# A change to a kernel

A Trainium2 kernel in Tile. Each change is traced through the code before it is run; then its result is given, and at the end why.

## The inputs

From the reference program:

~~~python
D_MODEL = 1024
BATCH = 1
SEQ = 512
DEPTH = 2
GRID_W = 64
CTX_LEN = 256
EPS = 1e-6
N_Q_HEADS = 8
N_KV_HEADS = 2
HEAD_DIM = 64
Q_PER_KV = N_Q_HEADS // N_KV_HEADS
ATTN_WIDTH = N_Q_HEADS * HEAD_DIM
KV_WIDTH = N_KV_HEADS * HEAD_DIM
Q_BLOCK = 128
ROPE_THETA = 10000.0
POOL_WINDOWS = (2, 4, 8, 16)
POOL_GROUP = 128
POOL_WIDTH = POOL_GROUP * len(POOL_WINDOWS)
SG_GROUPS = 4
SG_GROUP_WIDTH = 128
SG_CHUNK = 128
SG_WIDTH = SG_GROUPS * SG_GROUP_WIDTH
CONV_WIDTH = 512
CONV_K = 3
EVEN_IN = ATTN_WIDTH + 2 * KV_WIDTH + POOL_WIDTH
ODD_IN = 2 * SG_WIDTH + 3 * CONV_WIDTH
MIX_WIDTH = ATTN_WIDTH + POOL_WIDTH
N_GROUPS = 4
EXPERTS_PER_GROUP = 4
N_EXPERTS = N_GROUPS * EXPERTS_PER_GROUP
TOP_K = 2
D_EXPERT = 256
kernel_name = 'hybrid_diffusion_attn_pool_sgmlp_conv_hmoe'
~~~

The reference program's inputs, by name, type and shape:

~~~text
x: float32 [1, 512, 1024]
c: float32 [1, 1024]
ctx: float32 [1, 256, 1024]
c_ctx: float32 [1024]
mod_w: float32 [2, 1024, 6144]
mod_b: float32 [2, 6144]
norm1_g: float32 [2, 1024]
norm2_g: float32 [2, 1024]
even_w_in: float32 [1, 1024, 1280]
q_gain: float32 [1, 64]
k_gain: float32 [1, 64]
pool_w: float32 [1, 4, 128, 128]
pool_scale: float32 [1, 512]
even_w_out: float32 [1, 1024, 1024]
odd_w_in: float32 [1, 1024, 2560]
sg_gain: float32 [1, 4, 128]
sg_w: float32 [1, 4, 128, 128]
sg_b: float32 [1, 4, 128]
conv_w: float32 [1, 3, 1, 512]
odd_w_out: float32 [1, 1024, 1024]
router_g_w: float32 [2, 1024, 4]
router_g_b: float32 [2, 4]
router_e_w: float32 [2, 1024, 16]
router_e_b: float32 [2, 16]
w_gate: float32 [2, 16, 1024, 256]
w_up: float32 [2, 16, 1024, 256]
w_down: float32 [2, 16, 256, 1024]
~~~

## The kernel

This version passes the check below. Parts that the changes do not touch are left out, as marked.

~~~python
from contextlib import ExitStack
import numpy as np
import concourse.bass as bass
import concourse.bacc as bacc
import concourse.tile as tile
from concourse import mybir
from concourse.bass_utils import run_bass_kernel_spmd
F32 = mybir.dt.float32
F32R = mybir.dt.float32r
BF16 = mybir.dt.bfloat16
I32 = mybir.dt.int32
AF = mybir.ActivationFunctionType
# ... lines 13 to 16 left out
D = 1024
SEQ = 512
# ... lines 19 to 25 left out
NE = 16
DE = 256
# ... lines 28 to 31 left out
HALF = D // 2
ORD = [4 * (u % 4) + u // 4 for u in range(NE)]
# ... lines 34 to 43 left out
V_COLS, V_N = _layout([("c", 16), ("n1", 16), ("psc", 4), ("sgg", 4), ("cw", 12),
                       ("qg", 64), ("qgs", 64), ("kg", 64), ("kgs", 64), ("rb", 40),
                       ("bsh", 16), ("bsc", 16)])
def shape_constants():
    a = np.zeros((128, C_N), np.float32)
# ... lines 49 to 57 left out
    pos = np.arange(SEQ)
    rows = (pos // 64).astype(np.float32)[:, None] * inv
    cols = (pos % 64).astype(np.float32)[:, None] * inv
# ... lines 61 to 64 left out
    e = np.zeros((4, 16), np.float32)
    t = np.arange(SEQ)
    for g, w in enumerate(WINS):
        lo = np.clip(t - w // 2, 0, SEQ)
        hi = np.clip(t + w - w // 2, 0, SEQ)
        ic = (1.0 / (hi - lo)).astype(np.float32)
# ... lines 71 to 74 left out
    js = np.zeros((128, 2, 2), np.float32)
# ... lines 76 to 79 left out
    jr = np.zeros((128, 4), np.float32)
# ... lines 81 to 84 left out
def small_vectors(i):
    a = np.zeros((128, V_N), np.float32)
# ... lines 87 to 102 left out
    put("rb", np.concatenate([np.asarray(i["router_g_b"]), np.asarray(i["router_e_b"])], 1).reshape(1, 40))
    return a
def lay_out(i):
# ... lines 106 to 114 left out
    n2 = np.zeros((2, 64, 512), np.float32)
# ... lines 116 to 133 left out
    out["rw"] = rw.reshape(2, KT, 128, 20).transpose(0, 2, 1, 3).reshape(2, 128, KT * 20)
    gu = np.stack([f["w_gate"], f["w_up"]], 3)
    gu = gu.reshape(2, NE, 2, 4, 128, 2, 2, DE // 2).transpose(0, 1, 2, 4, 3, 6, 5, 7)
    out["wgu"] = np.ascontiguousarray(gu).reshape(2 * NE * 2 * 128, 4 * 2 * DE)
    wd = f["w_down"].reshape(2, NE, 2, 128, D).transpose(0, 1, 3, 2, 4)
# ... lines 139 to 145 stand in the diff
GATE = 13
YS, GB = 3, 8
AHD, LAG = 1, 1
TK = (13, 14, 15, 17, 18, 19, 21, 22, 23, 25, 26, 27, 29, 30, 31, 33, 34, 36)
FN, FD = 4, 7
# ... lines 151 to 153 left out
class Builder:
    def __init__(self, tc, ins, out):
        self.tc, self.nc, self.i, self.out = tc, tc.nc, ins, out
        self.fillers = []
        self.nraw = 0
# ... lines 159 to 162 left out
    def C(self, name, lo=0, hi=None):
        o, n = C_COLS[name]
        if o < C_FIRST:
            return self.cst0[:, o + lo:o + (n if hi is None else hi)]
        o -= C_FIRST
        return self.cst[:, o + lo:o + (n if hi is None else hi)]
    def V(self, name, lo=0, hi=None):
        o, n = V_COLS[name]
        return self.vec[:, o + lo:o + (n if hi is None else hi)]
    def pool(self, es, name, bufs=1, **kw):
        return es.enter_context(self.tc.tile_pool(name=name, bufs=bufs, reuse_waits="tile", **kw))
    def build(self):
        tc = self.tc
        with ExitStack() as es:
            self.k = self.pool(es, "const")
            self.dr = es.enter_context(tc.tile_pool(name="dram", bufs=1, space=bass.MemoryType.DRAM))
            self.rawp = self.pool(es, "raw", bufs=RAW1)
            self.wsp = self.pool(es, "wsp", bufs=3)
# ... lines 181 to 185 left out
    def layer(self, l):
        with ExitStack() as mx:
# ... lines 188 to 191 left out
            with es:
                self.raw2 = self.pool(es, f"raw2_{l}", bufs=RAW2, side="right")
# ... lines 194 to 199 left out
    def fill_with(self, gen):
        self.fillers.append(gen)
    def fill(self, n=1):
        while n > 0 and self.fillers:
            try:
                next(self.fillers[0])
                n -= 1
            except StopIteration:
                self.fillers.pop(0)
    def tick(self):
        self.fill(TK.count(self.ticks))
        self.ticks += 1
    def fill_all(self):
        self.fill(1 << 30)
    def raw(self, src, pool=None):
        t = (pool or self.rawp).tile([128, 2048], F32, name="raw")
# ... lines 216 to 222 stand in the diff
                t = self.raw(src, p)
# ... lines 224 to 247 stand in the diff
        nc.scalar.copy(hi, src)
        nc.vector.tensor_tensor(lo, src, hi.bitcast(F32), op=ALU.subtract)
    def rsqrt_steps(self, out, ss, n):
        v = self.nc.vector
        m = out.shape[1]
# ... lines 253 to 255 left out
        yield v.tensor_scalar(h, ss, 0.5 / n, 0.5 * EPS, op0=ALU.mult, op1=ALU.add).ins
        yield v.tensor_scalar(y.bitcast(I32), h.bitcast(I32), -0.5, float(0x5F3759DF - (1 << 22) - (1 << 31)),
                              op0=ALU.mult, op1=ALU.add).ins
        for it in range(3):
            if m == 1:
                yield v.scalar_tensor_tensor(t, y, h, y, op0=ALU.mult, op1=ALU.mult).ins
            else:
                yield v.tensor_tensor(t, y, y, op=ALU.mult).ins
                yield v.tensor_tensor(t, t, h, op=ALU.mult).ins
            yield v.scalar_tensor_tensor(out if it == 2 else y, t, 1.5, y, op0=ALU.subtract, op1=ALU.mult).ins
    def in_turn(self):
        prev = []
        def link(ins):
            if prev:
                self.tc.add_manual_dep(ins, prev[-1].name,
                                       mybir.DependencyInfo(mybir.DependencyClass.NoSync, mybir.DependencyReason.DATA),
                                       reason="in_turn")
            prev.append(ins)
        return link
    def in_turn_with(self, ins, before):
        self.tc.add_manual_dep(ins, before.name,
                               mybir.DependencyInfo(mybir.DependencyClass.NoSync, mybir.DependencyReason.DATA),
                               reason="in turn")
    def rsqrt(self, out, ss, n):
        for ins in self.rsqrt_steps(out, ss, n):
            pass
        return ins
    def setup(self):
# ... lines 284 to 291 left out
        self.x_load = [nc.sync.dma_start(self.h[:, t], xv[:, t]).ins for t in range(NT)]
# ... lines 293 to 297 left out
        nc.scalar.activation(self.sc, self.V("c"), AF.Silu)
# ... lines 299 to 303 left out
        self.recI = k.tile([128, NT, 2], BF16, name="recI")
        for t in range(NT):
            nc.gpsimd.memset(self.recI[:, t, 0:1], 256.0 * t - OOB)
        self.oob = k.tile([128, 5], BF16, name="oob")
        nc.gpsimd.memset(self.oob, 0.0)
# ... lines 309 to 314 stand in the diff
    def table(self, func):
        t = self.sm.tile([128, 1], F32, name="tbl", bufs=1)
        self.nc.scalar.activation(t, self.ident[:, 0:1], func)
    def warm(self, n, after=None, sync=False, out=None):
        kind = mybir.DependencyClass.Sync if sync else mybir.DependencyClass.NoSync
        for _ in range(n):
            m = self.nc.tensor.matmul(self.ada if out is None else out, self.ones_b, self.ones_b[:, None, :].to_broadcast([128, 4, 128]),
                                      start=True, stop=True).ins
            if after is not None:
                self.tc.add_manual_dep(m, after.name, mybir.DependencyInfo(kind, mybir.DependencyReason.DATA),
                                       reason="clock")
                after = None
# ... lines 327 to 340 left out
    def front_end(self, l, fq):
# ... lines 342 to 344 left out
        nc.scalar.copy(row, self.ada[:, :256])
# ... lines 346 to 356 left out
    def ahead(self, loads, n=2):
        got = []
        for j in range(len(loads) + n):
            if j < len(loads):
                got.append(loads[j]())
            if j >= n:
                yield j - n, got[j - n]
    def adaln_front(self, l):
        loads = [lambda n=n: self.raw(self.i["modw"][l, 0, n]) for n in range(8)]
        for n, w in self.ahead(loads):
# ... lines 367 to 369 left out
            yield
    def adaln_back(self, l):
# ... lines 372 to 374 left out
        for n, w in self.ahead(loads):
# ... lines 376 to 386 left out
            yield
    def router_parts(self, l, row, j0):
# ... lines 389 to 403 left out
        nc.vector.tensor_tensor(self.cb[l], ps, self.V("rb", 20 * l, 20 * l + 20), op=ALU.add)
    def adaln_back_dve(self, l):
        nc = self.nc
        scv = self.sc.rearrange("p (k m) -> p k m", m=2)
        steps = [(G, hf, kp) for G in (1, 2) for hf in range(2) for kp in range(4)]
        def load(G, hf, kp):
            src = self.i["modw"][l, G, 2 * kp:2 * kp + 2, :, hf * 1024:(hf + 1) * 1024]
            return self.raw(src.rearrange("k p n -> p k n")).rearrange("p (k n) -> p k n", k=2)
        def finish(G, hf, acc):
            for j in range(2):
                r = 32 * (2 * hf + j)
                nc.tensor.matmul(self.ada[r:r + 1], self.C("iota", 1, 2), acc[:, j * 512:(j + 1) * 512],
                                 start=True, stop=True, tile_position=(0, r))
            if hf == 0:
                nc.gpsimd.dma_start(self.modb.rearrange("(j r) n -> j r n", r=32)[:, 0], self.i["modb"][l, G - 1])
            if hf:
# ... lines 420 to 425 left out
        for n, w in self.ahead([lambda a=a: load(*a) for a in steps], AHD):
            G, hf, kp = steps[n]
            if kp == 0:
                acc = self.ad.tile([128, 1024], F32, name="acc", bufs=2)
            for k in range(2):
                s = scv[:, 2 * kp + k, 0:1]
                if kp == k == 0:
                    nc.scalar.activation(acc, w[:, k], AF.Copy, scale=s)
                else:
                    nc.vector.scalar_tensor_tensor(acc, w[:, k], s, acc, op0=ALU.mult, op1=ALU.add)
            if kp == 3:
                late.append((n + LAG, (G, hf, acc)))
            if late and late[0][0] <= n:
                finish(*late.pop(0)[1])
            yield
        for _ in range(LAG):
            yield
        while late:
            finish(*late.pop(0)[1])
    def back_end(self, l, G, n2=None):
        nc = self.nc
        row = self.ad.tile([128, 512], F32, name="row", bufs=2 if n2 is None else 1)
        nc.vector.tensor_tensor(row, self.ada, self.modb, op=ALU.add)
        if G == 2:
            if n2 is None:
# ... lines 451 to 458 left out
    def bcast(self, nm, pool, eng=None):
        t = pool.tile([128, D], F32, name="bc_" + nm)
        G, j = {"g1": (0, 0), "sh2": (0, 2), "s2": (1, 0)}[nm]
        src = self.rowd[self.l, G:G + 1, j:j + 2].rearrange("a j n -> a (j n)")
        (eng or self.nc.gpsimd).dma_start(t, src.to_broadcast([128, D]))
        self.bc[nm] = t
    def row_ss(self, s, pool, nm="junk", bufs=1):
        ss = self.sm.tile([128, 1], F32, name="ss", bufs=4)
        junk = pool.tile([128, D], BF16, name=nm, bufs=bufs)
        self.last_sq = self.nc.scalar.activation(junk, s, AF.Square, accum_out=ss).ins
# ... lines 469 to 473 left out
    def normed(self, srcs, pool):
        ss = [self.row_ss(s, pool) for s in srcs]
        rs = [self.sm.tile([128, 1], F32, name="rstd", bufs=4) for _ in srcs]
# ... lines 477 to 479 left out
        for _ in range(4):
            link(next(steps[0]))
        for t in range(len(srcs)):
            for _ in range(4):
                link(next(steps[t]))
                if t + 1 < len(srcs):
                    link(next(steps[t + 1]))
            xn = pool.tile([128, D], F32, name="xn", bufs=len(srcs))
            link(self.nc.vector.tensor_scalar(xn, srcs[t], rs[t], None, op0=ALU.mult).ins)
            outs.append(xn)
        return outs
    def mod_T(self, xns, l, m, hi, lo, kt, ps, tmp, act=False, after=None):
# ... lines 492 to 496 left out
        a = nc.scalar.activation(hi[:, kt, :], ps, AF.Identity, bias=b, scale=s).ins
        if after is not None:
            self.in_turn_with(a, after)
        full = tmp.tile([128, n], F32, name="full")
        if act:
            nc.scalar.activation(full, ps, AF.Identity, bias=b, scale=s)
        else:
            nc.vector.tensor_scalar(full, ps, s, b, op0=ALU.mult, op1=ALU.add)
        nc.vector.tensor_tensor(lo[:, kt, :], full, hi[:, kt, :].bitcast(F32), op=ALU.subtract)
# ... lines 506 to 510 left out
    def chunks(self, w, nk):
        for c in range(2):
            yield from self.chunk(w, c, nk)
# ... lines 514 to 518 left out
    def dense_tok(self, raws, aT, pp, toks=range(NT)):
# ... lines 520 to 529 left out
    def dense_feat(self, raws, aT, pp):
        outs = [pp.tile([128, 512], F32, name="acc", bufs=self.nacc) for _ in range(4)]
# ... lines 532 to 549 left out
    def even_mixer(self):
        nc, tc, i = self.nc, self.tc, self.i
        with ExitStack() as es:
# ... lines 553 to 558 left out
            with ExitStack() as e1:
# ... lines 560 to 566 left out
                with ExitStack() as e2:
# ... lines 568 to 626 left out
                    def pproj(c, c2):
                        for k4, h, l in self.chunk(wp[c], c2, 4):
                            kt = 4 * c + k4
# ... lines 630 to 642 left out
                    for t in range(2):
                        r = self.row_rstd(cx[:, t], Q, "rp_s", 2)
                        nc.scalar.activation(cx[:, t], cx[:, t], AF.Copy, scale=r)
# ... lines 646 to 657 left out
                    next(rc)
                    rq = self.rope_q(qsb, qtab, qT, pp, Q)
                    next(rq)
                    pproj(1, 0)
                    self.fill(2)
                    next(rk, None)
                    rc.send((None, Q))
                    next(rc, None)
                    for _ in range(4):
                        next(rq)
                    pproj(1, 1)
                    self.fill(2)
                    for _ in rq:
                        pass
                    pT = []
                    for g in range(4):
                        if g % 2 == 0:
                            pt = self.rawp.tile([128, 2048], F32, name="raw")
                            nc.gpsimd.memset(pt, 0.0)
                        o = (g % 2) * PL
                        nc.scalar.copy(pt[:, o + 8:o + 8 + SEQ], ps[g])
                        pT.append((pt[:, o:o + PL], pt[:, 2 * PL:2 * PL + PL]))
# ... lines 680 to 695 left out
    def rope_q(self, qsb, tab, qT, pp, T):
# ... lines 697 to 704 left out
        yield
        for t in range(NT):
# ... lines 707 to 710 left out
            st = self.wsp.tile([128, 1024], F32R, name="wh").rearrange("p (h a d) -> p h a d", h=NH, a=2)
            self.split_to(st[:, :, 0], st[:, :, 1], t2[:, 0])
            yield
            if t % 2 == 0:
                two = pp.tile([128, NT, 256], F32, name="kvp").rearrange("p (a b) n -> p a (b n)", a=2)
            for g in range(2):
# ... lines 717 to 720 left out
                nc.vector.tensor_copy(q, ps) if g else nc.scalar.copy(q, ps)
            yield
    def rope_kv(self, kv, nt, kc0, kT, vst, pp, K):
# ... lines 724 to 734 left out
        tab, T = yield
        if tab is None:
# ... lines 737 to 741 left out
        yield
        for t0 in range(0, nt, 2):
            st = self.wsp.tile([128, 1024], F32R, name="wl").rearrange("p (t h q a d) -> p t h q a d", t=2, h=2, q=2, a=2)
            xt = x[:, t0:t0 + 2]
            for dd in range(2):
                nc.scalar.copy(st[:, :, :, 0, dd], xt)
                nc.vector.tensor_tensor(st[:, :, :, 1, dd], xt, st[:, :, :, 0, dd].bitcast(F32), op=ALU.subtract)
            for t in range(2):
# ... lines 750 to 754 left out
                nc.scalar.copy(kT[:, :, :, kc * 128:(kc + 1) * 128], ps)
    def attn(self, qT, kT, vst, pT):
        nc = self.nc
        with ExitStack() as e1:
            pp = self.opp = self.pool(self.mx, "at_ps", space=PSUM)
            S = self.pool(e1, "at_s", bufs=2)
            st = {}
            def scores(h, t):
                sp = pp.tile([128, 1024], F32, name="sp", bufs=2)
                kv = h // 4
                for a, b in ((0, 512), (512, NKEY)):
                    for p in range(2):
                        nc.tensor.matmul(sp[:, a:b], qT[:, h, t * 128:(t + 1) * 128], kT[:, kv, p, a:b],
                                         start=(p == 0), stop=(p == 1))
                mx = self.sm.tile([128, 1], F32, name="mx", bufs=4)
                st["last"] = nc.vector.tensor_reduce(mx, sp[:, :NKEY], axis=AX.X, op=ALU.max).ins
                nb = self.sm.tile([128, 1], F32, name="nb", bufs=4)
                nc.vector.tensor_scalar(nb, mx, -0.125, None, op0=ALU.mult)
                pe = S.tile([128, NKEY], F32, name="pe")
                if t % 2 == 0:
                    st["sm", h, t // 2] = self.sm.tile([128, 2], F32, name="psum", bufs=4)
                nc.scalar.activation(pe, sp[:, :NKEY], AF.Exp, bias=nb, scale=0.125,
                                     accum_out=st["sm", h, t // 2][:, t % 2:t % 2 + 1])
                st["pe", h, t] = pe
            def transp(h, t):
                pe = st.pop(("pe", h, t))
                if t % 2 == 0:
                    st["p", h, t // 2] = tuple(S.tile([128, NKC, 256], F32R, name=n) for n in ("ph", "pl"))
                ph, pl = st["p", h, t // 2]
                ts = slice((t % 2) * 128, (t % 2) * 128 + 128)
                for a in range(2):
# ... lines 786 to 790 left out
                    self.split_to(ph[:, cs, ts], pl[:, cs, ts], tp)
            def values(h, tt):
                kv = h // 4
                ph, pl = st.pop(("p", h, tt))
# ... lines 795 to 798 left out
                os = S.tile([128, 256], F32, name="os")
                nc.scalar.copy(os, po[:, :256])
                ri = self.sm.tile([128, 2], F32, name="ri", bufs=4)
                nc.vector.reciprocal(ri, st.pop(("sm", h, tt)))
# ... lines 803 to 805 left out
                if h % 2 == 0:
                    st["otm"] = S.tile([128, 2, 2, HD], F32, name="otm")
                otm = st["otm"]
                nc.vector.tensor_tensor(otm[:, :, h % 2], ov, ri[:, :, None].to_broadcast([128, 2, HD]), op=ALU.mult)
                if h % 2:
# ... lines 811 to 813 left out
                    ts = slice(tt * 256, (tt + 1) * 256)
                    self.split_to(self.mixhead[:, 0, h // 2, ts], self.mixhead[:, 1, h // 2, ts], p3)
            its = [(h, 2 * tt + t2) for tt in range(2) for h in range(NH) for t2 in range(2)]
            n = len(its)
            for j in range(n + 3):
# ... lines 819 to 828 left out
                if j == 15:
                    poolw = self.wsp.tile([128, 1024], F32, name="wl")
# ... lines 831 to 834 left out
    def pooling(self, g, pT, poolw, pp, after):
# ... lines 836 to 845 left out
        with self.tc.issue_after(after):
            o = 8 - w // 2
            ed = self.sm.tile([128, 2, 8], F32, name="ed")
            for e, a in ((0, 0), (1, SEQ - 8)):
                nc.vector.tensor_tensor(ed[:, e], cur[:, o + a:o + a + 8], inv[:, g, 8 * e:8 * e + 8], op=ALU.mult)
                nc.vector.tensor_tensor(ed[:, e], ed[:, e], p[:, 8 + a:16 + a], op=ALU.subtract)
            d = p[:, 8:8 + SEQ]
            nc.vector.scalar_tensor_tensor(d, cur[:, o:o + SEQ], 1.0 / w, d, op0=ALU.mult, op1=ALU.subtract)
# ... lines 854 to 858 left out
        nc.scalar.activation(self.mixpool[:, 0, g], ps, AF.Copy, scale=s)
        nc.vector.scalar_tensor_tensor(self.mixpool[:, 1, g], ps, s, self.mixpool[:, 0, g].bitcast(F32),
                                       op0=ALU.mult, op1=ALU.subtract)
    def odd_mixer(self):
        nc, tc, i = self.nc, self.tc, self.i
        with ExitStack() as e1:
# ... lines 865 to 869 left out
            nc.gpsimd.memset(self.modb, 0.0)
            self.fill_with(self.adaln_back_dve(1))
            self.nacc = 5
            pp = self.pool(e1, "od_ps", space=PSUM)
            B = self.pool(e1, "od_b")
# ... lines 875 to 881 stand in the diff
                xns = self.normed([self.h[:, t] for t in range(NT)], N)
                for kt in range(KT):
                    self.mod_T(xns, 1, 0, xh, xl, kt, pp.tile([128, 512], F32, name="tr", bufs=2), N)
            T = self.pool(e1, "od_t")
            aT = (xh, xl)
            with tc.issue_after(self.last_sq):
                self.table(AF.Exp)
            sgw = T.tile([128, 512], F32, name="sgw")
            sgbt = T.tile([128, 512], F32, name="sgb")
            with tc.issue_after(self.last_sq):
# ... lines 892 to 897 stand in the diff
                nc.scalar.activation(sq, vs[t], AF.Square)
                nc.vector.tensor_reduce(ss[:, 4 * t:4 * t + 4], sq.rearrange("p (g c) -> p g c", g=4), axis=AX.X, op=ALU.add)
            r = self.sm.tile([128, 16], F32, name="vrs")
            self.rsqrt(r, ss, 128)
            vn = []
            for t in range(NT):
# ... lines 904 to 906 left out
                vn.append(v)
# ... lines 908 to 919 left out
            for g in range(4):
                nc.scalar.copy(z[:, g, 1:1 + SEQ], hs[g])
# ... lines 922 to 926 left out
            for g in range(4):
                zc = T.tile([128, SEQ], F32, name="zc", bufs=2)
                nc.scalar.activation(zc, z[:, g, 0:SEQ], AF.Copy, scale=cw[:, 0, g:g + 1])
# ... lines 930 to 940 left out
    def op_acc(self):
        t = self.opp.tile([128, 1024], F32, name="sp", bufs=2)
        return [t[:, 0:512], t[:, 512:1024]]
    def op_load(self, wname, half):
        ws = {c: self.raw(self.i[wname][half, c]) for c in (1, 0)}
        return [lambda c=c, c2=c2: [(4 * c + k, h, lo) for k, h, lo in self.chunk(ws[c], c2, 4)] for c, c2 in self.ORDER]
    def op_proj(self, outs, ch, toks, kfirst, klast):
        for kt, h, lo in ch:
            m = (self.mixhead if kt < 4 else self.mixpool)[:, :, kt % 4]
            for t in toks:
                sl = slice(t * 128, (t + 1) * 128)
                self.mm3(outs[t], m[:, 0, sl], m[:, 1, sl], h, lo, kt == kfirst, kt == klast)
# ... lines 953 to 956 left out
    def out_proj(self, wname, l):
        nc, tc = self.nc, self.tc
        R = self.R
        self.td = self.dr.tile([2 * SEQ, HALF], F32, name=f"td{l}")
        self.acc = self.out.rearrange("s (h d) -> (s h) d", h=2) if l == 1 else self.dr.tile([2 * SEQ, HALF], F32, name="hd")
# ... lines 962 to 966 left out
        g2 = self.bc["g2"] = R.tile([128, HALF], F32, name="bc_g2")
        for j in range(2):
            (nc.scalar if G2Q else nc.gpsimd).dma_start(g2[64 * j:64 * j + 64], self.rowd[l, 1, 2 + j:3 + j].to_broadcast([64, HALF]))
# ... lines 970 to 973 left out
        with ExitStack() as es:
            S = self.pool(es, f"op{l}")
# ... lines 976 to 980 left out
            def logits(src, half, dst):
                ps = pp.tile([128, 512], F32, name="tp", bufs=2).rearrange("p (k n) -> p k n", k=4)
                for k4 in range(4):
                    nc.tensor.transpose(ps[:, k4], src[:, k4 * 128:(k4 + 1) * 128], self.ident)
                tT = S.tile([128, 4, 128], F32, name="tT", bufs=2)
                nc.scalar.copy(tT, ps)
                def products():
                    for k4 in range(4):
                        kt = 4 * half + k4
                        m = nc.tensor.matmul(dst, tT[:, k4], rw[:, kt], start=False, stop=(kt == KT - 1),
                                             skip_group_check=True)
                    return m.ins
                return products
            def scaled(t, half):
                cs = slice(half * 512, (half + 1) * 512)
                if not half:
                    us[t] = S.tile([128, D], F32, name="u", bufs=3)
                return nc.vector.tensor_tensor(us[t][:, cs], self.h[:, t, cs], self.bc["s2"][:, cs], op=ALU.mult).ins
            def update(y, t, half):
                cs = slice(half * 512, (half + 1) * 512)
                z = S.tile([128, 512], F32, name="yo", bufs=2)
# ... lines 1002 to 1004 left out
                junk = S.tile([128, 512], BF16, name="junk")
# ... lines 1006 to 1024 left out
            def store(t, r, cut=0, q=None):
# ... lines 1026 to 1028 left out
                if cut < D:
                    nc.scalar.activation(u[:, cut:], u[:, cut:], AF.Copy, scale=r)
# ... lines 1031 to 1041 left out
            for n in range(4):
                chs.append(w1[n]())
# ... lines 1044 to 1046 left out
                if parts:
                    parts.pop(0)()
                parts.append(tr(n, 0))
# ... lines 1050 to 1053 left out
            for n in (3, 2, 1, 0):
# ... lines 1055 to 1057 left out
                else:
                    late.append(ch)
                if n == 3:
                    parts.pop(0)()
                    parts += [tr(0, 1), tr(1, 1)]
                    ra = rstd(0)
                if n == 2:
                    parts.pop(0)()
                    parts.pop(0)()
# ... lines 1067 to 1070 left out
            rb = {}
            for t in (2, 3):
# ... lines 1073 to 1080 left out
                rb[t], last_rs = rstd1(t)
# ... lines 1082 to 1084 left out
                store(t, rb[t], CUT[t - 2], nc.scalar if t - 2 in SQ else None)
            self.warm(WR[0], m)
            with tc.issue_after(last_rs):
                for t in (2, 3):
                    lgs(t, rb[t])
    def moe(self, l):
        nc = self.nc
        with ExitStack() as es:
            R = self.R = self.pool(es, f"mt{l}")
# ... lines 1094 to 1101 stand in the diff
            if l == 0:
                accv = self.acc.rearrange("(t p h) d -> t p (h d)", p=128, h=2)
                for t in range(NT):
                    ld = nc.sync.dma_start(self.h[:, t], accv[t]).ins
                    self.behind_adds(ld)
                    if not t:
                        self.h_load = ld
    def route(self, R, pp):
# ... lines 1110 to 1117 left out
        rec = R.tile([128, NE, NT, 5], BF16, name="rec")
        nc.scalar.copy(rec[:, :, :, 0:2], self.recI[:, None].to_broadcast([128, NE, NT, 2]))
# ... lines 1120 to 1135 left out
        pos = pp.tile([128, 512], F32, name="hp")[:, :(NT + 1) * NE].rearrange("p (t e) -> p t e", e=NE)
        for t in range(NT + 1):
            for s in range(t):
                m = nc.tensor.matmul(pos[:, t], self.ones_b, A[:, s], start=(s == 0), stop=(t == NT and s == NT - 1))
            if t < NT:
                nc.tensor.matmul(pos[:, t], self.tri_b, A[:, t], start=(t == 0), stop=True)
        pa = R.tile([128, NT, NE], F32, name="pa")
        v.tensor_tensor(pa, pos[:, 0:NT], A, op=ALU.mult)
        cnt = R.tile([128, NE], F32, name="cnt")
        v.tensor_copy(cnt, pos[:, NT])
        self.warm(WR[1], m.ins)
        yield pa, rec, cnt
# ... lines 1148 to 1157 left out
        v.tensor_tensor(eg, g, gmx[:, :, None].to_broadcast([128, NT, 4]), op=ALU.subtract)
# ... lines 1159 to 1162 left out
        v.tensor_tensor(ex, m[1], m[0], op=ALU.subtract)
# ... lines 1164 to 1174 left out
        v.tensor_copy(rec[:, :, :, 2], tE(f(Wt)))
        v.tensor_tensor(wr, tE(f(Wt)), rec[:, :, :, 2], op=ALU.subtract)
        v.tensor_copy(rec[:, :, :, 3], wr)
        v.tensor_tensor(wq, wr, rec[:, :, :, 3], op=ALU.subtract)
        v.tensor_copy(rec[:, :, :, 4], wq)
        yield
    def route_extra(self, R, tb):
        nc, v = self.nc, self.nc.vector
        cnt = tb["cnt"]
# ... lines 1184 to 1203 left out
        v.tensor_tensor(off, xid, cb[:, None, 0:NE].to_broadcast([128, NX, NE]), op=ALU.subtract)
# ... lines 1205 to 1210 left out
        tb.update(selx=selx, off=off, xe=xe, nx=nx)
    def onehot(self, pos, b, pool):
        oh = pool.tile([128, NT, 2, 64], BF16, name="oh", bufs=4)
        io = self.C("iota", 1 + 64 * b, 65 + 64 * b)
        self.nc.vector.tensor_tensor(oh, io[:, None, None, :].to_broadcast([128, NT, 2, 64]),
                                     pos[:, :, None, None].to_broadcast([128, NT, 2, 64]), op=ALU.is_equal)
        return oh.rearrange("p t h s -> p t (h s)")
    def slots(self, oh, rec, ps, ids=True):
        n = ps.shape[-1]
        if ids:
            self.nc.tensor.matmul(ps, self.tri_b, self.oob[:, :n], start=True, stop=False)
        for t in range(NT):
            m = self.nc.tensor.matmul(ps, oh[:, t], rec[:, t], start=(t == 0 and not ids), stop=(t == NT - 1))
        return m.ins
    def decode_idx(self, ps, n, R, tag):
        idx = R.tile([128, n], I32, name="idx" + tag)
        with self.nc.allow_low_precision(reason="integers"):
            return idx, self.nc.vector.tensor_reduce(idx, ps[:, :, 0:2], axis=AX.X, op=ALU.add).ins
# ... lines 1229 to 1232 left out
    def experts(self, l, es):
        nc, tc = self.nc, self.tc
        R = self.R
        S = self.pool(es, f"mo{l}", bufs=2)
        pp = self.pool(es, f"mop{l}", space=PSUM)
        rt = self.route(R, pp)
        pa, rec, cnt = next(rt)
        tb = dict(pa=pa, rec=rec, cnt=cnt)
        gui, dni = self.i["wgu"], self.i["wdn"]
        ids, ws_, th, ws, gu, nrows = {}, {}, {}, {}, {}, {}
        def table():
            return pp.tile([128, 512], F32, name="hp")[:, :20].rearrange("p (e c) -> p e c", c=5)
        pairs = [(u, k) for u in range(2) for k in range(2)]
        ohs = {}
        def onehots(a):
            for u, k in pairs:
                ohs[a + u, k] = self.onehot(pa[:, :, ORD[a + u]], k, S)
        def group(a):
            sp = table()
            for u, k in pairs:
                self.slots(ohs.pop((a + u, k)), rec[:, ORD[a + u]], sp[:, 2 * u + k])
            idx, _ = self.decode_idx(sp, 4, R, str(a))
            w = self.decode_w(sp[:, :, 2:5], 4, R, str(a))
            for u, k in pairs:
                j = 2 * u + k
                ids[a + u, k], ws_[a + u, k] = idx[:, j:j + 1], w[:, j:j + 1]
        def first_group():
            sp = table()
            order = [(0, 0), (1, 0), (0, 1), (1, 1)]
            for n in range(5):
                if n < 4:
                    u, k = order[n]
                    ohs[u, k] = self.onehot(pa[:, :, ORD[u]], k, S)
                if n:
# ... lines 1267 to 1290 stand in the diff
                self.slots(ohs.pop((a + u, k)), rec[:, ORD[a + u], :, 2:5], sp[:, 2 * u + k, 2:5], False)
            w = self.decode_w(sp[:, :, 2:5], 4, R, f"f{a}")
            for u, k in pairs:
                ws_[a + u, k] = w[:, 2 * u + k:2 * u + k + 1]
        def load(u):
            if u >= NE:
                return xload[u - NE]()
            le = l * NE + ORD[u]
            ws = [self.raw_any(gui[(le * 2 + c) * 128:(le * 2 + c + 1) * 128]) for c in range(2)]
            ws.append(self.raw_any(dni[le * 128:(le + 1) * 128]))
            return ws
        def counts():
# ... lines 1303 to 1305 left out
            for u in range(0, NE, 4):
                _, r = nc.values_load_multi_w_load_instructions(
                    c[0:1, u:u + 4], engines=[ENG.PE, ENG.Activation, ENG.DVE], min_val=0, max_val=SEQ,
                    skip_runtime_bounds_check_because="numbers of tokens")
                regs += r
# ... lines 1311 to 1318 stand in the diff
            gu[0] = self.gu_new(pp)
            for c in range(2):
                self.gu_half(gu[0], th[0, 0], ws[0], c)
# ... lines 1322 to 1337 stand in the diff
                if more:
# ... lines 1339 to 1355 stand in the diff
                    ahead += 1
                def one():
                    self.down(hf, u, 0, ws_[u, 0], ws[u], pp)
                def rest(a, b):
                    if more:
                        self.gu_half(gu[u + 1], th[u + 1, 0], ws[u + 1], 1, a, b)
                def both():
                    t1 = self.unit_t(u, 1, S, pp)
                    one()
                    g1 = self.gu_new(pp)
                    for c in range(2):
                        self.gu_half(g1, t1, ws[u], c)
                    s1 = self.gated(g1, S)
                    rest(0, 2)
                    h1 = self.hidden(s1, S, pp)
                    rest(2, 4)
                    self.down(h1, u, 1, ws_[u, 1], ws[u], pp)
# ... lines 1373 to 1376 left out
                        one()
                        rest(0, 4)
                else:
                    both()
                th.pop((u + 1, 0), None)
# ... lines 1382 to 1388 stand in the diff
        self.extras(l, tb, S, pp, nst)
    def rows(self, u, k, idx):
        self.gather[u] = self.nc.gpsimd.indirect_dma_start(out=self.gbuf[u % len(self.gbuf)][:, k], out_offset=None,
                                                           in_=self.td,
                                                           in_offset=bass.IndirectOffsetOnAxis(ap=idx, axis=0),
                                                           bounds_check=2 * SEQ - 1, oob_is_err=False).ins
    def unit_t(self, u, k, S, pp):
        nc = self.nc
        g = self.gbuf[u % len(self.gbuf)]
# ... lines 1398 to 1400 left out
        tf = S.tile([128, 4, 128], F32, name="tf", bufs=3)
        nc.scalar.copy(tf[:, 0:2], tp[:, 0:2])
        nc.vector.tensor_copy(tf[:, 2:4], tp[:, 2:4])
        return tf
    def gu_new(self, pp):
        return pp.tile([128, DE], F32, name="gu", bufs=2)
    def gu_half(self, gu, tf, ws, c, a=0, b=4):
# ... lines 1408 to 1414 stand in the diff
        nc = self.nc
# ... lines 1416 to 1429 stand in the diff
        yp = pp.tile([128, HALF], F32, name="yp", bufs=2)
# ... lines 1431 to 1437 stand in the diff
        tc = self.tc
        s = self.nc.gpsimd.indirect_dma_start(out=self.acc, out_offset=bass.IndirectOffsetOnAxis(ap=idx, axis=0),
                                              in_=self.ys[u % len(self.ys)][:, k], in_offset=None,
                                              bounds_check=2 * SEQ - 1, oob_is_err=False, compute_op=ALU.add).ins
        if after is not None:
# ... lines 1443 to 1454 left out
    def wait_for(self, ins, before):
        self.tc.add_manual_dep(ins, before.name,
                               mybir.DependencyInfo(mybir.DependencyClass.Sync, mybir.DependencyReason.DATA),
                               reason="the same rows")
    def behind_adds(self, ins):
# ... lines 1460 to 1465 stand in the diff
        v.tensor_tensor(px, tb["pa"], tb["off"][:, x, None, :].to_broadcast([128, NT, NE]), op=ALU.add)
        v.tensor_tensor(px, px, tb["selx"][:, x, None, :].to_broadcast([128, NT, NE]), op=ALU.mult)
        pos = R.tile([128, NT], F32, name="posx")
        v.tensor_reduce(pos, px, axis=AX.X, op=ALU.add)
        rx = R.tile([128, NT, 3, NE], F32, name="rx")
        v.tensor_tensor(rx, tb["rec"][:, :, :, 2:5].rearrange("p e t c -> p t c e"),
                        tb["selx"][:, x, None, None, :].to_broadcast([128, NT, 3, NE]), op=ALU.mult)
        rr = R.tile([128, NT, 3], F32, name="rr")
        v.tensor_reduce(rr, rx, axis=AX.X, op=ALU.add)
# ... lines 1475 to 1483 stand in the diff
        pc = self.C("pcol")
        for c in range(3):
            m, o = (256.0, l * NE * 256 + c * 128) if c < 2 else (128.0, l * NE * 128)
            v.scalar_tensor_tensor(wi[:, c:c + 1], tb["xe"][:, x:x + 1], m, pc, op0=ALU.mult, op1=ALU.add)
            v.tensor_scalar(wi[:, c:c + 1], wi[:, c:c + 1], float(o), None, op0=ALU.add)
        wii = R.tile([128, 3], I32, name="wii" + tag)
        v.tensor_copy(wii, wi)
        def load():
            ws = []
            for c in range(3):
                t = self.raw2.tile([128, 2048], F32, name="raw")
                src = self.i["wgu"] if c < 2 else self.i["wdn"]
# ... lines 1496 to 1504 stand in the diff
            tb["nx"][0:1, 0:1], engines=list(mybir.ALL_ENGINES), min_val=0, max_val=NX,
            skip_runtime_bounds_check_because="the number of further blocks")
        with ExitStack() as es:
            for x in range(x0, NX):
                es.enter_context(tc.If(regs[0] > x))
                ids, w, load = self.extra_tables(l, x, tb, S, pp, "d")
                ws = load()
                for k in range(2):
                    self.rows(NE + x, k, ids[k])
                    gu = self.gu_new(pp)
                    tf = self.unit_t(NE + x, k, S, pp)
                    for c in range(2):
                        self.gu_half(gu, tf, ws, c)
                    self.down(self.hidden(self.gated(gu, S), S, pp), NE + x, k, w[k], ws, pp)
                    self.add_rows(NE + x, k, ids[k])
NAMES = ["x", "ctx", "cst", "vec", "modw", "modb", "n2", "wq", "wkv", "wp", "woe", "wodd", "woo",
         "poolw", "sgw", "sgb", "rw", "wgu", "wdn"]
def kernel(**inputs):
    arrays = lay_out(inputs)
    nc = bacc.Bacc("TRN2", target_bir_lowering=False, num_devices=1)
    ins = {n: nc.dram_tensor(n, arrays[n].shape, mybir.dt.from_np(arrays[n].dtype), kind="ExternalInput").ap()
           for n in NAMES}
    out = nc.dram_tensor("out", (SEQ, D), F32, kind="ExternalOutput").ap()
    with tile.TileContext(nc) as tc:
        Builder(tc, ins, out).build()
    r = run_bass_kernel_spmd(nc, [{n: arrays[n] for n in NAMES}], core_ids=[0])
    return r.results[0]["out"].reshape(1, SEQ, D)
~~~

## The check

Each version is built for the chip and then run in the instruction-level simulator with its race detector on. The run must end, and the outputs must be finite and agree with the reference within bounds. A version can fail by a data race, a semaphore race, a deadlock, NaN or inf, wrong values, a read of memory that it has not written, or a refusal by the build. The simulator fills memory that was never written with NaN and refuses most reads of bytes that still belong to an earlier tile. Tile gives a tile its slot at its first write; tiles of one tag take their slots in the order in which the code first writes them, while other ready work may be reordered; a deadlock over slots is found when the kernel is built. The race detector takes semaphore waits and drains, with what follows from them, as order. Queue order serves between TensorE's matmuls and transposes, except in the row-tile case below; on another engine it does not order a compute instruction's write after an earlier compute instruction's read, whatever the distance. It also counts as data races, when nothing orders them, two engines on one PSUM bank and 32-partition quadrant, reads included; two matmuls from different row tiles of one tiling mode into one bank and quadrant; and two Pool instructions in which different Q7 cores both read or both write the same 16 partitions, the cores being counted from each operand's start partition. A wait on an engine's compute instruction covers its earlier compute instructions. Most reads of SBUF or PSUM bytes last written under another tensor's name are refused, padding included.

## Change 1, to the kernel above

~~~diff
--- before.py
+++ after.py
@@ -139,7 +139,9 @@
     out["wdn"] = wd.reshape(2 * NE * 128, 2 * D)
     return {k: np.ascontiguousarray(v) for k, v in out.items()}
 CUT, SQ, G2Q = (0, 640), (1,), 1
-WE, WR, WS = (32, 20), (0, 0, 20), (12, 24)
+WE, WR, WS = (32, 20), (0, 0, 4), (12, 24)
+PLAN = {0: (("o", 4), ("t", 4)), 1: (("o", 2), ("w", 2), ("o", 6)), 2: (("t", 6), ("o", 8)), 3: (("t", 8), ("o", 10)),
+        4: (("t", 10),), 5: (("o", 12),), 6: (("t", 12),), 7: (("o", 14),), 8: (("t", 14),)}
 RAW1, RAW2, RAW3 = 4, 6, 1
 STRAIGHT = (2, 0)
 CTX_ACT = True
@@ -216,7 +218,7 @@
         self.last_load = self.nc.sync.dma_start(t, src).ins
         return t
     def raw_any(self, src):
-        n = self.nraw % (RAW1 + RAW2 + RAW3 + 2)
+        n = self.nraw % (RAW1 + RAW2 + RAW3 + 5)
         self.nraw += 1
         for p, k in ((self.raw2, RAW2), (self.rawp, RAW1), (self.raw3, RAW3)):
             if n < k:
@@ -224,24 +226,33 @@
                 break
             n -= k
         else:
-            t = self.h[:, 2 * n:2 * n + 2].rearrange("p a d -> p (a d)")
-            self.last_load = self.nc.sync.dma_start(t, src).ins
+            if n < 2:
+                t = self.h[:, 2 * n:2 * n + 2].rearrange("p a d -> p (a d)")
+                self.last_load = self.nc.sync.dma_start(t, src).ins
+            else:
+                t = None
+                ts = self.wsp.tile([128, 1024], F32, name="wh"), self.wsp.tile([128, 1024], F32, name="wl")
+                for j in range(2):
+                    self.last_load = self.nc.sync.dma_start(ts[j], src[:, j * 1024:j * 1024 + 1024]).ins
         self.flight.append(self.last_load)
         if len(self.flight) > FLY and self.nraw > FLY0:
             self.tc.add_manual_dep(self.last_load, self.flight[-1 - FLY].name,
                                    mybir.DependencyInfo(mybir.DependencyClass.Sync, mybir.DependencyReason.DATA),
                                    reason="few loads in flight")
-        if GATE <= self.nraw <= RAW1 + RAW2 + RAW3 + 2:
+        if GATE <= self.nraw <= RAW1 + RAW2 + RAW3 + 5:
             self.tc.add_manual_dep(self.last_load, self.gather[1].name,
                                    mybir.DependencyInfo(mybir.DependencyClass.Sync, mybir.DependencyReason.DATA),
                                    reason="behind the first gathers")
-        return t
+        return ts if n >= 2 and t is None else (t[:, :1024], t[:, 1024:])
     def split(self, src):
         nc = self.nc
         hi = self.wsp.tile([128, 1024], F32R, name="wh")
         lo = self.wsp.tile([128, 1024], F32R, name="wl")
         self.last_hi = nc.scalar.copy(hi, src).ins
-        nc.vector.tensor_tensor(lo, src, hi.bitcast(F32), op=ALU.subtract)
+        last_lo = nc.vector.tensor_tensor(lo, src, hi.bitcast(F32), op=ALU.subtract).ins
+        if self.ends:
+            self.in_turn_with(self.last_hi, self.ends[1])
+            self.in_turn_with(last_lo, self.ends[2])
         return hi, lo
     def split_to(self, hi, lo, src):
         nc = self.nc
@@ -309,6 +320,7 @@
         nc.gpsimd.memset(self.oob[0:1, 0:1], OOB)
         nc.gpsimd.memset(self.oob[64:65, 0:1], 1.0)
         self.gather = {}
+        self.ends = None
         self.cb = [k.tile([128, 20], F32, name=f"cb{l}") for l in range(2)]
         self.rowd = self.dr.tile([2, 2, 4, 512], F32, name="rowd")
         self.bc = {}
@@ -875,7 +887,7 @@
             xh = B.tile([128, KT, SEQ], F32R, name="xh")
             xl = B.tile([128, KT, SEQ], F32R, name="xl")
             if WE[0]:
-                self.warm(WE[0], self.last_pe)
+                self.warm(WE[0], self.ends[0])
                 self.warm(WE[1], self.h_load, True)
             with ExitStack() as e2:
                 N = self.pool(e2, "od_n")
@@ -892,6 +904,7 @@
                 nc.scalar.dma_start(sgw, i["sgw"])
                 nc.scalar.dma_start(sgbt, i["sgb"])
             vs = self.dense_tok(self.pre[0], aT, pp)
+            self.ends = None
             ss = self.sm.tile([128, 16], F32, name="vss")
             for t in range(NT):
                 sq = T.tile([128, 512], F32, name="zc", bufs=2)
@@ -1094,8 +1107,6 @@
             self.raw3 = self.pool(es, f"raw3_{l}", bufs=RAW3) if RAW3 else None
             self.nraw = 0
             self.gbuf = [R.tile([128, 2, HALF], F32, name=f"gath{j}") for j in range(GB)]
-            for g in self.gbuf:
-                nc.scalar.activation(g.rearrange("p b d -> p (b d)"), self.h[:, 0], AF.Copy, scale=0.0)
             self.ys = [R.tile([128, 2, HALF], F32, name=f"ys{j}") for j in range(YS)]
             self.added = {}
             self.experts(l, es)
@@ -1267,24 +1278,33 @@
                     u, k = order[n - 1]
                     j = 2 * u + k
                     m = self.slots(ohs[u, k], rec[:, ORD[u], :, 0:2], sp[:, j, 0:2])
+                    self.warm(2, m)
                     ids[u, k], last = self.decode_idx(sp[:, j:j + 1], 1, R, f"f{j}")
                     self.rows(u, k, ids[u, k])
-            second_group()
+            m = second_group()
             self.warm(WR[2], m)
+            zeros(self.gbuf[4:6])
             next(rt)
+            self.table(AF.Silu)
+            zeros(self.gbuf[6:] + self.ys)
             for u in range(2):
                 th[u, 0] = self.unit_t(u, 0, S, pp)
         def second_group():
             sp = table()
             onehots(2)
             for u, k in pairs:
-                self.slots(ohs.pop((2 + u, k)), rec[:, ORD[2 + u], :, 0:2], sp[:, 2 * u + k, 0:2])
+                m = self.slots(ohs.pop((2 + u, k)), rec[:, ORD[2 + u], :, 0:2], sp[:, 2 * u + k, 0:2])
+                self.warm(2, m)
             idx, _ = self.decode_idx(sp, 4, R, "s")
             for u in range(2):
                 for k in range(2):
                     j = 2 * u + k
                     ids[2 + u, k] = idx[:, j:j + 1]
                     self.rows(2 + u, k, ids[2 + u, k])
+            return m
+        def zeros(ts):
+            for t in ts:
+                nc.scalar.activation(t.rearrange("p b d -> p (b d)"), self.h[:, 0], AF.Copy, scale=0.0)
         def weights(a):
             sp = table()
             for u, k in pairs:
@@ -1311,8 +1331,9 @@
             return regs
         nst = STRAIGHT[l]
         n = NE + nst
-        xload = {}
+        xload, xt = {}, {}
         with tc.manual_schedule(engines={ENG.PE, ENG.Activation, ENG.DVE}):
+            zeros(self.gbuf[:4])
             first_group()
             ahead = 4
             ws[0] = load(0)
@@ -1322,16 +1343,11 @@
             th.pop((0, 0))
             onehots(0)
             weights(0)
-            for y in self.ys:
-                nc.scalar.activation(y[:, 1], self.h[:, 0, :HALF], AF.Copy, scale=0.0)
             regs = counts()
             for u in range(n):
                 if u + 1 < n:
                     ws[u + 1] = load(u + 1)
                 sg = self.gated(gu[u], S)
-                if u == 6:
-                    for x in range(nst):
-                        (ids[NE + x, 0], ids[NE + x, 1]), (ws_[NE + x, 0], ws_[NE + x, 1]), xload[x] = self.extra_tables(l, x, tb, S, pp, str(x))
                 if u + 2 < n:
                     th[u + 2, 0] = self.unit_t(u + 2, 0, S, pp)
                 more = u + 1 < n
@@ -1339,17 +1355,23 @@
                     gu[u + 1] = self.gu_new(pp)
                     self.gu_half(gu[u + 1], th[u + 1, 0], ws[u + 1], 0, 0, 2)
                 hf = self.hidden(sg, S, pp)
-                self.last_pe = self.last_hidden
+                self.ends = self.last_hidden, self.last_hf, self.last_hm
                 if more:
                     self.gu_half(gu[u + 1], th[u + 1, 0], ws[u + 1], 0, 2, 4)
                 gu.pop(u)
-                if u == 1:
-                    onehots(2)
-                    weights(2)
-                a = {0: 4, 1: 6}.get(u, u + 6 if u % 2 == 0 else NE)
-                if a < NE:
-                    onehots(a)
-                    group(a)
+                for what, a in PLAN.get(u, ()):
+                    if what == "w":
+                        weights(a)
+                    elif what == "t":
+                        group(a)
+                    else:
+                        onehots(a)
+                for x in range(nst):
+                    if u == 5 + 2 * x:
+                        xt[x] = self.extra_parts(l, x, tb, S, pp, str(x))
+                        next(xt[x])
+                    if u == 6 + 2 * x:
+                        (ids[NE + x, 0], ids[NE + x, 1]), (ws_[NE + x, 0], ws_[NE + x, 1]), xload[x] = next(xt[x])
                 while ahead < min(n, u + GB) and (ahead, 0) in ids:
                     for k in range(2):
                         self.rows(ahead, k, ids[ahead, k])
@@ -1382,7 +1404,7 @@
                 ws.pop(u)
                 for k in range(2):
                     self.add_rows(u, k, ids[u, k], self.gather[ahead - 1])
-                if u == 4:
+                if u == 3:
                     self.route_extra(R, tb)
         if l == 0:
             self.pre = [self.raws("wodd", g) for g in (1, 2)]
@@ -1408,7 +1430,7 @@
         for k4 in range(a, b):
             for j in range(2):
                 self.nc.tensor.matmul(gu[64 * j:64 * j + 64], tf[:, k4, 64 * c:64 * c + 64],
-                                      ws[c][:, k4 * 512 + j * 256:k4 * 512 + j * 256 + 256],
+                                      ws[c][k4 // 2][:, k4 % 2 * 512 + j * 256:k4 % 2 * 512 + j * 256 + 256],
                                       start=(c == k4 == 0), stop=(c == 1 and k4 == 3), tile_position=(0, 64 * j),
                                       skip_group_check=True)
     def gated(self, gu, S):
@@ -1416,14 +1438,14 @@
         sg = S.tile([128, 128], F32, name="sg")
         nc.scalar.activation(sg, gu[:, 0:128], AF.Silu)
         hm = S.tile([128, 128], F32, name="hm")
-        nc.vector.tensor_tensor(hm, gu[:, 128:256], sg, op=ALU.mult)
+        self.last_hm = nc.vector.tensor_tensor(hm, gu[:, 128:256], sg, op=ALU.mult).ins
         return hm
     def hidden(self, hm, S, pp):
         nc = self.nc
         hp = pp.tile([128, 512], F32, name="hp")[:, :128]
         self.last_hidden = nc.tensor.transpose(hp, hm, self.ident).ins
         hf = S.tile([128, 128], F32, name="hf")
-        nc.scalar.copy(hf, hp)
+        self.last_hf = nc.scalar.copy(hf, hp).ins
         return hf
     def down(self, hf, u, k, w, ws, pp):
         nc = self.nc
@@ -1431,7 +1453,7 @@
         for j in range(2):
             for c in range(2):
                 nc.tensor.matmul(yp[64 * c:64 * c + 64], hf[:, 64 * j:64 * j + 64],
-                                 ws[2][:, j * 1024 + c * 512:j * 1024 + c * 512 + 512],
+                                 ws[2][j][:, c * 512:c * 512 + 512],
                                  start=(j == 0), stop=(j == 1), tile_position=(0, 64 * c), skip_group_check=True)
         nc.vector.scalar_tensor_tensor(self.ys[u % len(self.ys)][:, k], yp, w, self.bc["g2"], op0=ALU.mult, op1=ALU.mult)
     def add_rows(self, u, k, idx, after=None):
@@ -1460,6 +1482,9 @@
         for o in self.added.values():
             self.wait_for(ins, o)
     def extra_tables(self, l, x, tb, S, pp, tag):
+        *_, r = self.extra_parts(l, x, tb, S, pp, tag)
+        return r
+    def extra_parts(self, l, x, tb, S, pp, tag):
         nc, v = self.nc, self.nc.vector
         R = self.R
         px = R.tile([128, NT, NE], F32, name="px")
@@ -1475,9 +1500,11 @@
         rb = R.tile([128, NT, 5], BF16, name="rrb")
         v.tensor_copy(rb[:, :, 2:5], rr)
         v.tensor_copy(rb[:, :, 0:2], self.recI)
+        ohs = [self.onehot(pos, k, S) for k in range(2)]
+        yield
         sp = pp.tile([128, 512], F32, name="hp")[:, :10].rearrange("p (e c) -> p e c", c=5)
         for k in range(2):
-            self.slots(self.onehot(pos, k, S), rb, sp[:, k])
+            self.slots(ohs[k], rb, sp[:, k])
         idx, _ = self.decode_idx(sp, 2, R, "x" + tag)
         w = self.decode_w(sp[:, :, 2:5], 2, R, "x" + tag)
         wi = R.tile([128, 3], F32, name="wif")
@@ -1496,9 +1523,9 @@
                 nc.gpsimd.indirect_dma_start(out=t, out_offset=None, in_=src,
                                              in_offset=bass.IndirectOffsetOnAxis(ap=wii[:, c:c + 1], axis=0),
                                              bounds_check=src.shape[0] - 1, oob_is_err=False)
-                ws.append(t)
+                ws.append((t[:, :1024], t[:, 1024:]))
             return ws
-        return [idx[:, k:k + 1] for k in range(2)], [w[:, k:k + 1] for k in range(2)], load
+        yield [idx[:, k:k + 1] for k in range(2)], [w[:, k:k + 1] for k in range(2)], load
     def extras(self, l, tb, S, pp, x0):
         nc, tc = self.nc, self.tc
         _, regs = nc.values_load_multi_w_load_instructions(
~~~

### Trace

1. Hunks in order.
- Constants: `WR[2]` goes from 20 to 4. New `PLAN` schedules onehots ("o"), groups ("t") and weights ("w") per unit.
- `raw_any`: the cycle grows from 13 to 16 buffers. The last three are pairs of `wsp` tiles, tags `wh`/`wl`. It returns a pair of [128,1024] halves.
- `split`: order edges to `self.ends`. `setup`: `self.ends = None`.
- `odd_mixer`: `self.ends[0]` replaces `last_pe`, and `ends` is reset after `dense_tok`.
- `moe`: the zeroing of `gbuf` is removed here. `experts`: `zeros` in four places, covering `gbuf` and all of `ys`.
- `first_group`/`second_group`: `warm(2, m)` on `self.ada`, and a returned `m`.
- Main loop: `PLAN` replaces the group arithmetic. `extra_tables` becomes the generator `extra_parts`, split at a `yield` after its two onehots. `route_extra` moves from u = 4 to u = 3.
- `gu_half`, `down`, the extra `load`: weights indexed by halves. `gated`, `hidden`: record `last_hm`, `last_hf`.

2. `raw_any` indices. With n = 0..5 raw2, 6..9 rawp, 10 raw3, 11..12 h, the remainder is 2, 3 or 4 for n = 13..15. The last form sets `t = None` and `ts`. `return ts if n >= 2 and t is None` leaves raw2 tiles with n = 2..5 on the other branch, because `t` is a tile there. `ts` is evaluated only where it was bound. The halves are 2 × 1024 = 2048 columns of `src`, matching `wgu` and `wdn` rows. No name is unbound.

3. Half indexing. Old offset `k4 * 512` for k4 = 0,1,2,3 is 0,512,1024,1536. New is half `k4 // 2` at `k4 % 2 * 512`, giving 0+0, 0+512, 1024+0, 1024+512. In `down`, `j * 1024 + c * 512` becomes half j at c*512. The extra `load` returns `(t[:, :1024], t[:, 1024:])`, the same form. These agree.

4. `wsp` slots. Three pairs per cycle of 16 against `self.wsp = self.pool(es, "wsp", bufs=3)`. The pair of load 13 is used by its own unit; the next use of that slot is load 29, many units later, so its readers are emitted earlier. Split's tiles are [128,1024] of 4 bytes too, so the slot size is unchanged. Only the second DMA of a pair gets the manual edges; they are pacing edges ("few loads in flight", "behind the first gathers"), and the slot dependency still covers the first DMA.

5. Zeroing. Is every `gbuf` zeroed before its first gather and read? `zeros(self.gbuf[:4])` precedes `first_group()`, which gathers units 0 and 1, and `second_group()` gathers 2 and 3. `zeros(self.gbuf[4:6])` and `zeros(self.gbuf[6:] + self.ys)` follow inside `first_group`, while the gathers for units 4 and up come in `while ahead < min(n, u + GB)`. The source `self.h[:, 0]` is read before loads 11 and 12 overwrite h in code order. Shapes are 2*512 = 1024 on both sides. `ys` gets both halves before any `down`. Nothing unwritten is read.

6. `warm(2, m)`. `slots` returns `m.ins`, so `after.name` exists. The matmuls write `self.ada`, which `warm(WR[2], m)` wrote at this stage already, and queue order serves between full-array TensorE instructions. `second_group` now returns the last `m`. This closes.

7. Tag "oh". `onehot` allocates `pool.tile([128, NT, 2, 64], BF16, name="oh", bufs=4)` from S: four slots. Each `onehots(a)` writes four tiles, for the four `pairs`. How many live tiles does `PLAN` need?
- Before the loop: onehots(0), weights(0) consume 4. Live 0.
- u=0: o4 (4), t4 (0).
- u=1: o2, w2 (0), o6 (4).
- u=2: t6 (0), o8 (4). u=3: t8 (0), o10 (4). u=4: t10 (0).
- u=5: o12 (4), with t12 only at u=6.
Up to here four slots suffice.

8. The rest of u = 5. For l = 0, `nst = STRAIGHT[0]` = 2, so x = 0 meets `if u == 5 + 2 * x`: `next(xt[x])` runs `extra_parts` to its first `yield`. Just before it stands `ohs = [self.onehot(pos, k, S) for k in range(2)]`, the same S, the same tag "oh". Live tiles become 4 + 2 = 6 in 4 slots. Could the fifth tile take a slot freed by an earlier set? The sets of 10 and before have all been read and released, but tiles of one tag are first written in code order, so the four slots went to the o12 tiles. The fifth write needs the release of an o12 tile.

9. Who releases an o12 tile? Its only reader is `self.slots(ohs.pop((a + u, k)), ...)` in `group(12)`, run by `("t", 12)` at u = 6. A release depends on all accessors. The DVE write of the extra onehot in u = 5 thus waits for TensorE matmuls of u = 6.

10. Can TensorE reach those matmuls? At u = 6 the code does `sg = self.gated(gu[u], S)`, whose `hm` is a DVE `tensor_tensor`, then `hidden(sg, ...)`, a TensorE transpose of `hm`, and only then the `PLAN` loop with `group(12)`. The block is `tc.manual_schedule(engines={ENG.PE, ENG.Activation, ENG.DVE})`, so these three engines keep the order in which the code writes. On DVE the extra onehot precedes u = 6's `hm`; on TensorE the transpose of `hm` precedes `group(12)`'s matmuls. The chain is: onehot(extra) waits for slots(12), slots(12) follows the transpose, the transpose waits for `hm`, and `hm` follows onehot(extra). That is a cycle. The rest of unit 5, including `down`'s DVE product, also sits behind the blocked write.

11. Does the older form avoid it? There `extra_tables` at u = 6 ran its onehots and `slots` together, with no onehots outstanding, since `onehots(a)` and `group(a)` were adjacent. The split at `yield` together with `("o", 12)` at u = 5 is new. The same collision recurs at u = 7, where o14 is live and x = 1 asks for two more.

12. Remaining places. `extra_parts` needs `tb["selx"]` and others at u = 5; `route_extra` at u = 3 supplies them. `*_, r = self.extra_parts(...)` consumes both yields; the first yields None, the second the result. In `extras` no other onehots are live. `split` in the odd mixer uses `self.ends` set in the loop, with NoSync edges to earlier instructions. Layer 1 has nst = 0, so only layer 0 meets the cycle.

13. Weighing. The weight-buffer, zeroing and index changes hold. The onehot slots do not: six live tiles in four slots, with the releasing reads behind the blocked engine. The cycle depends on no data and should be found over slots when the kernel is built, before anything runs. The remaining doubt is how strictly `manual_schedule` keeps the DVE order; if DVE could lift `hm` over the waiting onehot, the kernel would proceed. The forecast is a deadlock.

Verdict before the run: it deadlocks (chance of passing: 7 in 100).

### Result

The version deadlocked.

~~~text
DeadlockException: Deadlock detected!
Tile wh_4815 (needed by I-4817, InstDMACopy from kernel.py::236) is waiting for a slot of tag 'wh' (without tag= or offset=, a tile's tag is its name) of pool 'wsp' (bufs=3); all of that tag's slots are held by wh_4077, wh_4647, wh_4811.
Tile wl_4816 (needed by I-4818, InstDMACopy from kernel.py::236) is waiting for a slot of tag 'wl' (without tag= or offset=, a tile's tag is its name) of pool 'wsp' (bufs=3); all of that tag's slots are held by wl_4078, wl_4648, wl_4812.
Tile oh_4272 (needed by I-4273, InstTensorTensor from kernel.py::1226) is waiting for a slot of tag 'oh' (without tag= or offset=, a tile's tag is its name) of pool 'mo0' (bufs=4); all of that tag's slots are held by oh_4252, oh_4254, oh_4256, oh_4258.
Tile raw_4819 (needed by I-4820, InstDMACopy from kernel.py::218) is waiting for a slot of tag 'raw' (without tag= or offset=, a tile's tag is its name) of pool 'raw2_0' (bufs=6); all of that tag's slots are held by raw_4081, raw_4083, raw_4221, raw_4223, raw_4225, raw_4350.
If the tiles on a line above must be live at the same time, raise bufs= for their tag or give some of them another tag.
  line 1555, in kernel: with tile.TileContext(nc) as tc:
~~~

## Trying a fix

Steps 8 to 10 found it: `oh_4272` is the extra block's onehot, and `oh_4252` to `oh_4258` are the four of `("o", 12)`. The `wh`, `wl` and `raw` lines follow from it. The extra blocks must start after `("t", 14)`, which needs no further slots.

~~~diff
--- before.py
+++ after.py
@@ -1368,8 +1368,8 @@
                         onehots(a)
                 for x in range(nst):
-                    if u == 5 + 2 * x:
+                    if u == 8 + 2 * x:
                         xt[x] = self.extra_parts(l, x, tb, S, pp, str(x))
                         next(xt[x])
-                    if u == 6 + 2 * x:
+                    if u == 9 + 2 * x:
                         (ids[NE + x, 0], ids[NE + x, 1]), (ws_[NE + x, 0], ws_[NE + x, 1]), xload[x] = next(xt[x])
                 while ahead < min(n, u + GB) and (ahead, 0) in ids:
~~~

At u = 8 `group(14)` has read the last planned onehots before the extra block writes its two; x = 0 ends at u = 9 and x = 1 runs at 10 and 11, so at most four are live. The gather of unit 17 moves from u = 10 to 11, still ahead of `unit_t` at u = 15. No space is added. The remaining risk is a second fault in the weight buffers or the odd mixer's order edges, hidden by the deadlock. Chance of passing: 84 in 100.

The patched version passed the check.

The run confirms that the build ends and the outputs agree; it was not run on a chip. The patch cures the fault: fewer onehots are live at once. "Must start after `("t", 14)`" is too strong: by the count `bufs=6` on `oh` would also cover 4 + 2, at a cost in space; that was not run. It gives up three trips of the extra tables' lead and one of unit 17's gather.

## Why change 1 failed

A tile holds a slot of its tag from its first write until its last access. A first write that needs one more slot waits, and the wait can never end if the freeing read stands behind that write through the engines' kept order and the data waits between them. The rule comes from the message (all of a tag's slots are held) and from the code's order. In the original kernel `self.slots(self.onehot(pos, k, S), rb, sp[:, k])` consumed each onehot at once, and `group(a)` directly followed `onehots(a)`.

On a chip. The build stops while the instructions are being ordered, so no program exists and nothing reaches a chip.

The trace in hindsight. The forecast was right. Step 8 decided it, by counting the live tiles against the slots; steps 9 and 10 closed the cycle. One count in step 1 is off: `zeros` is called in three places, those that step 5 lists, and the fourth occurrence is its definition; nothing rests on it. By their numbers the `wh` tiles of the message are likely those of loads 15, 29 and 30, with load 31 waiting; load 15 belongs to unit 5, whose weights `both()` reads after the blocked onehot in the code. Step 10's strict order under `manual_schedule` rested on a builder property that no printed line defines; the result settles the doubt of step 13, since `hm` was not lifted over the waiting onehot. The second collision that step 11 names, at u = 7 with `("o", 14)`, was not run as such, the build having stopped earlier; the patched version does not have it, because x = 0 now starts at u = 8, behind `("t", 14)`, and x = 1 at u = 10.

To carry over. When a change puts other code between a tile's write and its last read, as here by splitting them across loop trips, count the live tiles of the tag at every point, including those of other code that draws on the same tag, and check whether the read that frees a slot stands behind the blocked write.
